# A change to a kernel

A Trainium2 kernel in raw Bass. Each change is traced through the code before it is run; then its result is given, and at the end why.

## The inputs

From the reference program:

~~~python
D_MODEL = 1024
BATCH = 1
SEQ = 512
DEPTH = 1
CHUNK = 64
EPS = 1e-6
ROPE_THETA = 10000.0
NEG_INF = -1e30
ATT_HEADS = 8
ATT_KV_HEADS = 2
ATT_HEAD_DIM = D_MODEL // ATT_HEADS
WINDOW = 128
WINDOW_CHUNKS = WINDOW // CHUNK
RET_HEADS = D_MODEL // 256
RET_QK_DIM = 256
RET_V_DIM = 512
PEER_HEADS = 8
N_KEYS = 128
N_EXPERTS = N_KEYS * N_KEYS
PEER_QUERY_DIM = 256
PEER_TOPK = 16
PEER_TOKEN_BLOCK = 128
PLE_DIM = 256
ATT_Q_W = ATT_HEADS * ATT_HEAD_DIM
ATT_KV_W = ATT_KV_HEADS * ATT_HEAD_DIM
RET_QK_W = RET_HEADS * RET_QK_DIM
RET_V_W = RET_HEADS * RET_V_DIM
IN_SPLITS = (ATT_Q_W, ATT_KV_W, ATT_KV_W, RET_QK_W, RET_QK_W, RET_V_W, RET_V_W, D_MODEL, D_MODEL)
IN_W = sum(IN_SPLITS)
kernel_name = "hybrid_swa_retention_peer_block"
_drawn_inputs = setup_inputs
def setup_inputs(seed: int = 0) -> dict:
    key = jax.random.key(seed)
    ks = jax.random.split(key, 20)
    f32 = jnp.float32
    nrm = lambda k, shape, scale: jax.random.normal(k, shape, f32) * scale
    gain = lambda k, shape: 1.0 + 0.02 * jax.random.normal(k, shape, f32)
    return {
        "x": nrm(ks[0], (BATCH, SEQ, D_MODEL), 1.0),
        "p": nrm(ks[1], (DEPTH, BATCH, SEQ, PLE_DIM), 1.0),
        "mix_norm": gain(ks[2], (DEPTH, D_MODEL)),
        "w_in": nrm(ks[3], (DEPTH, D_MODEL, IN_W), D_MODEL ** -0.5),
        "attn_sinks": nrm(ks[4], (DEPTH, ATT_HEADS), 1.0),
        "w_o_att": nrm(ks[5], (DEPTH, ATT_Q_W, D_MODEL), ATT_Q_W ** -0.5),
        "w_o_ret": nrm(ks[6], (DEPTH, RET_V_W, D_MODEL), RET_V_W ** -0.5),
        "w_out": nrm(ks[7], (DEPTH, D_MODEL, D_MODEL), D_MODEL ** -0.5),
        "ffn_norm": gain(ks[8], (DEPTH, D_MODEL)),
        "w_peer_query": nrm(ks[9], (DEPTH, D_MODEL, PEER_HEADS * PEER_QUERY_DIM), D_MODEL ** -0.5),
        "peer_sub_keys": nrm(ks[10], (DEPTH, 2, N_KEYS, PEER_QUERY_DIM // 2), (PEER_QUERY_DIM // 2) ** -0.5),
        "peer_down": nrm(ks[11], (DEPTH, N_EXPERTS, D_MODEL), D_MODEL ** -0.5),
        "peer_up": nrm(ks[12], (DEPTH, N_EXPERTS, D_MODEL), PEER_HEADS ** -0.5),
        "ple_norm": gain(ks[13], (DEPTH, D_MODEL)),
        "w_ple_gate": nrm(ks[14], (DEPTH, D_MODEL, D_MODEL), D_MODEL ** -0.5),
        "w_ple_proj": nrm(ks[15], (DEPTH, PLE_DIM, D_MODEL), PLE_DIM ** -0.5),
        "final_norm": gain(ks[16], (D_MODEL,)),
    }
def setup_inputs(seed=0):
    import zlib
    import numpy as np
    out = dict(_drawn_inputs(seed))
    spreads = {}
    factors = {'attn_sinks': 8.0, 'ple_norm': 38.508, 'final_norm': 8.173}
    for name, (base, spread) in spreads.items():
        noise = np.random.default_rng([zlib.crc32(name.encode()), seed]).standard_normal(out[name].shape)
        drawn = base * np.exp(spread * noise) if base else spread * noise
        out[name] = __import__('jax').numpy.asarray(drawn.astype(out[name].dtype))
    for name, factor in factors.items():
        out[name] = (out[name] * factor).astype(out[name].dtype)
    return out
~~~

## The kernel

This version passes the check below. Parts that the changes do not touch are left out, as marked.

~~~python
from contextlib import ExitStack
import numpy as np
import concourse.bass as bass
from concourse import mybir
F32 = mybir.dt.float32
F32R = mybir.dt.float32r
U32 = mybir.dt.uint32
ALU = mybir.AluOpType
ACT = mybir.ActivationFunctionType
AX_X = mybir.AxisListType.X
D, S, CHUNK, EPS = 1024, 512, 64, 1e-6
AH, AKV, ADH = 8, 2, 128
RH, RDK, RDV = 4, 256, 512
PH, NKEY, TOPK = 8, 128, 16
PLE = 256
NEG = -1e30
P = 128
KT = D // P
TT = S // P
LOWEST = -3.0e38
AQ0, AK0, AV0 = 0, AH * ADH, AH * ADH + AKV * ADH
RQ0 = AV0 + AKV * ADH
# ... lines 23 to 26 left out
UW = 1024
RAW = 4
RING = 8
FILLERS = [("gr", KT - 2), ("gr", KT - 1), ("ga", 0), ("ga", 1)]
# ... lines 31 to 52 left out
UNITS = weight_units()
NU = len(UNITS)
UNIT = {k: n for n, k in enumerate(UNITS)}
DN0, UP0 = UNIT[("dn", 0)], UNIT[("up", 0)]
LEAD = 5
# ... lines 58 to 77 left out
OUT = {k: n for n, k in enumerate(projection_outputs())}
LAST_UNIT = {}
# ... lines 80 to 90 left out
USED_AT = {}
# ... lines 92 to 100 left out
S_AT = [sum(S - P * i for i in range(j)) for j in range(TT)]
SMALL = 3 * P + 4 * KT + AH + 2 * NKEY
SCRATCH = 15104
TD = S - P
TDT = TD // P
TG = 32
NTG = TD // TG
JQ = 4
STEP = 8
FIRST_Z = 8
AHEAD = 2
RAW_Q = 4
NPAIR = PH * TOPK
U_SLOTS = 4
V_SLOTS = 6
PLAIN_HEADS = 4
DOTS_DECODE, DOTS_HEAD = 2, 15
DOTS_EXP, DOTS_SELECT, DOTS_START = 6, 4, 8
DOTS_EARLY = (PH - 1) * DOTS_DECODE + (PH - PLAIN_HEADS) * DOTS_HEAD + DOTS_EXP + DOTS_SELECT
DOT_QUADS = (1, 4, 6, 9, 12, 14)
AXPY_LAG = 8
FETCH_PACE = ((0, 3), (4, 5), (6, 6), (21, 16), (25, 21), (40, 31), (44, 36), (59, 46), (61, 49), (76, 59),
              (78, 62), (88, 67))
def fetch_down_at(n):
    if n < DOTS_EARLY + 4:
        for (n0, e0), (n1, e1) in zip(FETCH_PACE, FETCH_PACE[1:]):
            if n < n1:
                return DN0 + e0 + (e1 - e0) * (n - n0) // (n1 - n0)
    if n < DOTS_EARLY + DOTS_START:
        return DN0 + 73 + (n - DOTS_EARLY - 4) * 2 // 3
    j, r = divmod(n - DOTS_EARLY - DOTS_START, len(DOT_QUADS))
    return DN0 + STEP * (FIRST_Z + 1 + j) + 3 + r
def up_unit_of(n):
    return 15 * n // 16
FETCH_DOWN, FETCH_UP, ADD_UP_AT = {}, {}, {}
for _n in range(NPAIR):
    FETCH_DOWN.setdefault(fetch_down_at(_n), []).append(_n)
    FETCH_UP.setdefault(UP0 + LEAD + up_unit_of(_n), []).append(_n)
    ADD_UP_AT.setdefault(up_unit_of(_n) + AXPY_LAG, []).append(_n)
def block_program(nc, xT_d, w_d, small_d, rope_r_d, decay_d, rope_a_d, mask_d, pT_d, down_d, up_d, out_d):
    gate_d = nc.dram_tensor("gate_scratch", (NTG, P, NKEY * TG), F32, kind="Internal").ap()
    act_d = nc.dram_tensor("act_scratch", (NKEY // 2, P, 2 * TD), F32, kind="Internal").ap()
    x_d = nc.dram_tensor("x_scratch", (P, KT, S), F32, kind="Internal").ap()
    with ExitStack() as ctx:
        def sb(name, shape, dt=F32):
            return ctx.enter_context(nc.sbuf_tensor(name, shape, dt))
        def sem(name):
            return ctx.enter_context(nc.semaphore(name))
# ... lines 149 to 155 left out
        b_lo = sb("b_lo", [P, KT, S], F32R)
        small = sb("small", [P, SMALL])
        ident, ones = small[:, 0:128], small[:, 128:256]
# ... lines 159 to 163 left out
        scr = sb("scr", [P, SCRATCH])
        def cut(at, n):
            assert at + n <= SCRATCH, (at, n)
            return scr[:, at:at + n]
        def cut3(at, a, b):
            return cut(at, a * b).rearrange("p (a b) -> p a b", a=a)
        yacc = cut3(0, KT, S)
# ... lines 171 to 204 left out
        posf = cut(3200, 128).rearrange("p (t a k) -> p t a k", t=TT, a=2)
        pick = cut(0, 2048).rearrange("p (n j) -> p n j", j=TOPK)
        sel_s = cut(11776, 1024).rearrange("p (t a n) -> p t a n", t=TT, a=2)
        gate_s = cut(3584, 512).rearrange("p (t n) -> p t n", t=TT)
        expert_of = cut(14592, NPAIR).bitcast(U32)
        dots, gate_sparse, act_sparse = cut(14720, NPAIR), cut(14848, NPAIR), cut(14976, NPAIR)
        u_ring = xT.rearrange("p k t -> p (k t)").rearrange("p (r n) -> p r n", r=U_SLOTS)
        v_ring = cut3(6912, V_SLOTS, D)
        def v_slot(n):
            return v_ring[:, n % V_SLOTS, :]
        gsum = misc[:, 72:104]
        stage = cut(0, 8192).rearrange("p (b j t) -> p b j t", b=2, t=TG)
        gate_hi = b_lo[:, 7, 0:TD]
        gate_lo = cut3(8192, TDT, P)
        keysT = cut3(8704, 2, TD)
        onehots = [b[:, 0:6, :].rearrange("p a n -> p (a n)").rearrange("p (b n q k) -> p b n q k", b=2, q=4, n=3)
                   for b in (b_hi, b_lo)]
        def onehot(q, x, n):
            return onehots[q // 2 % 2][:, q % 2, n, x, :]
        act = cut3(13056, 4, TD)
        spare = xT.rearrange("p k t -> p (k t)")[:, 0:8 * TD]
        halves = [cut(0, 8 * TD), cut(8 * TD, 8 * TD), spare]
        gates = [x[:, 0:JQ * TD].rearrange("p (g j t) -> p g j t", g=NTG, j=JQ) for x in halves]
        acts = [x[:, JQ * TD:2 * JQ * TD].rearrange("p (j t) -> p j t", j=JQ) for x in halves]
        wgt = cut3(16 * TD, 2, TD)
        pT = cut3(10240, 2, S)
        y_tok = cut3(0, TT, D)
        pproj = [cut(at, S) for at in (*range(5632, 8704, S), *range(9728, 10752, S))]
        final = cut3(0, KT, S)
        bank = ctx.enter_context(nc.psum_tensor("bank", [P, 8, 512], F32))
# ... lines 235 to 238 left out
        def merged(m):
            return yacc[:, m, :] if m < 3 else bank[:, m, :]
# ... lines 241 to 272 left out
        sel_ready, selT_done = sem("sel_ready"), sem("selT_done")
        oh_compared, oh_ready, oh_used = sem("oh_compared"), sem("oh_ready"), sem("oh_used")
# ... lines 275 to 294 left out
        w_rounds = w_d[0:NU // RAW * RAW].rearrange("(r s) p n -> s r p n", s=RAW)
        gate_quads = gate_d.rearrange("g p (i b n) -> b i p g n", b=2, n=JQ * TG)
        act_quads = act_d.rearrange("(i b a) p n -> b i p a n", b=2, a=2)
        gate_pairs = gate_d.rearrange("(i b) p n -> b i p n", b=2)
        act_pairs = act_d.rearrange("(i a) p n -> a i p n", a=STEP // 2)
        def scattered(q):
            return bank[:, 2 + q % 2, :].rearrange("p (t j) -> p t j", t=4)
        keys_T = keysT.rearrange("p n (i b c) -> p n i b c", i=NTG // 2, b=2)
        gates_T = bank[:, 6:8, 0:TD].rearrange("p n (i b c) -> p n i b c", i=NTG // 2, b=2)
        iota_p = bank[:, 6, TD:S]
        idx_p = bank[:, 7, 0:P]
        h_tok = bank[:, 4:6, :].rearrange("p b n -> p (b n)")
        y_sparse = bank[:, 4:6, :].rearrange("p b n -> p (b n)")
        UP_BANKS = ((6, 7), (2, 3), (0, 1))
        YT_BANKS = (6, 7, 2, 3, 4, 5, 6, 7)
        def proj_bank(key):
            return bank[:, OUT[key] % 2, :]
        def wait_output(eng, key):
            eng.wait_ge(proj_done, OUT[key] + 1)
        def wait_used(eng, u):
            kind, e = UNITS[u]
            if kind == "dn":
                eng.wait_ge(z_done, e + 1)
            elif kind == "up":
                eng.wait_ge(up_done, e + 1)
            else:
                eng.wait_ge(proj_done, USED_AT[u] + 1)
        def free_of(key):
            return proj_free[OUT[key] % 2]
# ... lines 324 to 343 left out
        def _(pool):
            def lower(s):
                return nc.gpsimd.tensor_tensor(w_lo[:, s, :], raw[:, s % RAW, :], w_hi[:, s, :].bitcast(F32),
                                               ALU.subtract)
# ... lines 348 to 352 left out
            for u in range(first * RING, NU):
                pool.wait_ge(hi_done, u + 1)
                lower(u % RING).then_inc(lo_done, 1)
                for n in FETCH_DOWN.get(u, ()):
# ... lines 357 to 360 left out
                    if n % TOPK == 0:
                        pool.wait_ge(expert_ready, n // TOPK + 1)
                    if n >= U_SLOTS:
                        pool.wait_ge(dot_done, n - U_SLOTS + 1)
# ... lines 365 to 367 left out
                for n in FETCH_UP.get(u, ()):
                    if n == 0:
                        for b in range(2):
                            pool.wait_ge(gate_written[b], 16 * (NTG // 2))
                        pool.wait_ge(p_split, 2)
                    if n >= V_SLOTS:
# ... lines 374 to 378 left out
        def _(sc):
            ahead = [0]
            tiles = [0]
            def upper(u, u_mod):
                s = u_mod % RAW
                sc.wait_ge(landed[s], 4 * (u - s) + 16)
                if isinstance(u, int) and u >= RING:
                    wait_used(sc, u - RING)
                nc.scalar.activation(w_hi[:, u_mod, :], raw[:, s, :], ACT.Copy).then_inc(hi_done, 1)
            def run_ahead(u):
                while ahead[0] <= min(u, NU - 1):
                    upper(ahead[0], ahead[0] % RING)
                    ahead[0] += 1
            def output(key):
                run_ahead(LAST_UNIT[key] + 4)
                wait_output(sc, key)
                return proj_bank(key)
            def to_tile(key, func):
                src = output(key)
                z = tiles[0]
                tiles[0] += 1
                if z >= 2:
                    sc.wait_ge(tile_free, z - 1)
                ins = nc.scalar.activation(tile2[:, z % 2, :], src, func)
                ins.then_inc(tile_ready, 1)
                sc.wait_ge(tile_ready, z + 1)
                sc.sem_inc(free_of(key), 1)
            def swap_halves(r, dst):
                z = tile2[:, (tiles[0] - 1) % 2, :]
                for half in range(2):
                    at = slice(64 * half, 64 * half + 64)
                    other = slice(64 - 64 * half, 128 - 64 * half)
                    sc.dma_start(dst[at, r % 2, :], z[other]).then_inc(swapped[r % 2], 16)
            def square(r, k):
                if k >= 3:
                    sc.wait_ge(sq_used, (KT - 1) * r + k - 2)
                elif k > 0 and r > 0:
                    sc.wait_ge(sq_used, (KT - 1) * r)
                dst = sq[:, k % 2, :] if k else ssum_p if r < 2 else ssum
                nc.scalar.activation(dst, xT[:, k, :], ACT.Square).then_inc(sq_ready, 1)
            def gained_upper(r, k, dst):
                nc.scalar.activation(dst[:, k, :], xT[:, k, :], ACT.Copy,
                                     scale=gains[:, r, k:k + 1]).then_inc(u_hi_ready, 1)
            def root(r):
                sc.wait_ge(ms_ready, r + 1)
                nc.scalar.activation(rms4, rms4, ACT.Sqrt).then_inc(rms_ready, 1)
            def norm_upper(r, k):
                sc.wait_ge(normed_ready, KT * r + k + 1)
                nc.scalar.activation(h_hi[:, k, :], normed[:, k % 2, :], ACT.Copy).then_inc(h_hi_ready, 1)
# ... lines 428 to 442 left out
            def transposed_upper(i, cs):
                for c in cs:
                    sc.wait_ge(tr_done, 4 * i + c + 1)
                    nc.scalar.activation(b_hi[:, c, :], bank[:, 6 + c % 2, :], ACT.Copy).then_inc(b_hi_ready, 1)
            for i in range(RH):
# ... lines 448 to 455 left out
                for t in range(TT):
                    src = output(("rv", i, t))
                    if i > 0 and t == 0:
                        sc.wait_ge(y_done, TT * i)
                    nc.scalar.activation(r_v_hi[:, t, :], src, ACT.Copy).then_inc(rv_hi_ready, 1)
                    if i > 0 and t == 0:
                        transposed_upper(i - 1, (2, 3))
                for t in range(TT):
                    src = output(("rg", i, t))
                    nc.scalar.activation(r_g[:, t, :], src, ACT.Silu).then_inc(rg_ready, 1)
                    sc.wait_ge(rg_ready, TT * i + t + 1)
                    sc.sem_inc(free_of(("rg", i, t)), 1)
# ... lines 468 to 473 left out
            for t in range(TT):
                src = output(("av", t))
                nc.scalar.activation(a_v[:, t, :], src[:, 0:AKV * ADH], ACT.Copy).then_inc(av_ready, 1)
                sc.wait_ge(av_ready, t + 1)
                sc.sem_inc(free_of(("av", t)), 1)
# ... lines 479 to 522 left out
            def key_scores(m):
                sc.wait_ge(ks_done, m + 1)
                if m >= 8:
                    sc.wait_ge(s12_free, m - 7)
                nc.scalar.activation(s12[:, m % 8].rearrange("p t k -> p (t k)"), bank[:, 2 + m % 2, :],
                                     ACT.Copy).then_inc(s12_ready, 1)
# ... lines 529 to 539 left out
            for m in range(RAW_Q, 2 * PH):
                src = output(("pq", m))
                sc.wait_ge(ks_done, m - 1)
                nc.scalar.activation(tile2[:, m % 2, :], src, ACT.Copy).then_inc(qp_ready, 1)
                sc.wait_ge(qp_ready, m + 1)
                sc.sem_inc(free_of(("pq", m)), 1)
                key_scores(m - 1)
            key_scores(2 * PH - 1)
            run_ahead(DN0 + LEAD - 1)
            def gelu(i, c):
                e = STEP * i + c
                u = DN0 + LEAD + e
                if isinstance(i, int) and i == 0:
                    upper(u, u % RING)
                else:
                    sc.wait_ge(z_done, e - (RING - LEAD - 1))
                    upper(u, (DN0 + LEAD + c) % RING)
                sc.wait_ge(z_done, e + 1)
                if c % 2 == 0 and not (isinstance(i, int) and STEP * i + c < 4):
                    sc.wait_ge(act_written[c // 2 % 2], 32 * i + 16 * (c // 4))
                nc.scalar.activation(act[:, c % 4, :], bank[:, c % 2, 0:TD], ACT.Gelu_apprx_tanh).then_inc(act_ready, 1)
                if c % 2 == 1:
                    sc.wait_ge(act_ready, e + 1)
                    sc.dma_start(act_pairs[c // 2][i], act[:, c % 4 - 1:c % 4 + 1, :].rearrange("p a t -> p (a t)")).then_inc(
                        act_written[c // 2 % 2], 16)
            def stage_gates(j, q):
                b, t = q // (TG // 4), 4 * (q % (TG // 4))
                if t == 0 and not isinstance(j, int):
                    sc.wait_ge(gate_written[b], 16 * j)
                sc.wait_ge(oh_used, 16 * j + (q + 1))
                nc.scalar.activation(stage[:, b, :, t:t + 4].rearrange("p j t -> p t j"), scattered(q),
                                     ACT.Copy).then_inc(stage_ready, 1)
            def store_gates(j, b):
                sc.wait_ge(stage_ready, 16 * j + 8 * (b + 1))
                sc.dma_start(gate_pairs[b][j], stage[:, b].rearrange("p j t -> p (j t)")).then_inc(gate_written[b], 16)
            def gelu_turn(i):
                for c in range(STEP):
                    gelu(i, c)
            def read_back(h):
                (i, b), r = divmod(h, 2), h % 3
                sc.dma_start(gates[r].rearrange("p g j t -> p g (j t)"), gate_quads[b][i]).then_inc(gate_landed[r], 16)
                for par in range(2):
                    sc.wait_ge(act_written[par], 32 * i + 16 * (b + 1))
                sc.dma_start(acts[r].rearrange("p (a j) t -> p a (j t)", a=2), act_quads[b][i]).then_inc(acts_landed[r], 16)
            def gate_turn(j):
                for c in range(STEP):
                    stage_gates(j, 2 * c)
                    gelu(j + (FIRST_Z + 1), c)
                    stage_gates(j, 2 * c + 1)
                    if c == 1 and not isinstance(j, int):
                        store_gates(j - 1, 1)
                    if c == 5:
                        store_gates(j, 0)
            gelu_turn(0)
            with sc.Fori(1, FIRST_Z - 1) as i:
                gelu_turn(i)
            for c in range(STEP):
                if c == 3:
                    sc.wait_ge(top_ready, 1)
                    nc.scalar.activation(gate_s.rearrange("p t n -> p (t n)"), gate_s.rearrange("p t n -> p (t n)"),
                                         ACT.Exp).then_inc(gexp_ready, 1)
                gelu(FIRST_Z - 1, c)
            for c in range(STEP):
                if c == 0:
                    sc.wait_ge(selT_done, 1)
                    for n in range(2):
                        nc.scalar.activation(keysT[:, n, :], bank[:, 2 + n, 0:TD], ACT.Copy).then_inc(keysT_ready, 1)
                gelu(FIRST_Z, c)
            gate_turn(0)
            sc.dma_start(pT[:, :, :], pT_d).then_inc(p_landed, 16)
            with sc.Fori(1, NTG // 2) as j:
                gate_turn(j)
            store_gates(NTG // 2 - 1, 1)
            sc.wait_ge(p_landed, 16)
            sc.wait_ge(oh_used, TD // 4)
            for k in range(2):
                nc.scalar.activation(b_hi[:, 6 + k, :], pT[:, k, :], ACT.Copy).then_inc(p_hi_ready, 1)
            def weight_upper(e, c):
                sc.wait_ge(wgt_ready, e + 1)
                if not isinstance(e, int) or e >= 4:
                    sc.wait_ge(up_done, e - 3)
                nc.scalar.activation(b_hi[:, c % 4, 0:TD], wgt[:, c % 2, :], ACT.Copy).then_inc(wgt_hi_ready, 1)
            def up_turn(i):
                last = i == NKEY // STEP - 1
                for c in range(STEP):
                    e = STEP * i + c
                    upper(UP0 + LEAD + e, (UP0 + LEAD + e) % RING)
                    if not last or c + AHEAD < STEP:
                        weight_upper(e + AHEAD, (c + AHEAD) % STEP)
                    if c % JQ == JQ - 1 and e // JQ + 3 < NKEY // JQ:
                        sc.wait_ge(wgt_ready, e + 1)
                        read_back(e // JQ + 3)
            for c in range(STEP):
# ... lines 633 to 636 left out
                if c == 2:
                    for b in range(2):
                        sc.wait_ge(gate_written[b], 16 * (NTG // 2))
                    read_back(0)
                    read_back(1)
# ... lines 642 to 644 left out
            for i in range(NKEY // STEP - 1):
                up_turn(i)
            sc.wait_ge(wgt_ready, NKEY - STEP)
            sc.dma_start(xT[:, :, :], x_d).then_inc(x_back, 16)
            up_turn(NKEY // STEP - 1)
            ahead[0] = UP0 + NKEY + LEAD
            def evict(t, b, at):
                nc.scalar.activation(y_tok[:, t, at], bank[:, b, :], ACT.Copy).then_inc(y_act_ready, 1)
            sc.wait_ge(wgt_ready, NKEY)
            sc.wait_ge(axpy_done, NPAIR)
# ... lines 655 to 661 left out
            def embed(m):
                src = output(("pp", m))
                nc.scalar.activation(pproj[m], src, ACT.Copy).then_inc(pproj_ready, 1)
                sc.wait_ge(pproj_ready, m + 1)
                sc.sem_inc(free_of(("pp", m)), 1)
# ... lines 667 to 685 left out
        def _(pe):
            def mm3(out, a_hi, a_lo, c_hi, c_lo, first, last):
                nc.tensor.matmul(out, a_hi, c_hi, start=first, stop=False)
                nc.tensor.matmul(out, a_hi, c_lo, start=False, stop=False)
                return nc.tensor.matmul(out, a_lo, c_hi, start=False, stop=last)
            def bank_free(key):
                n = OUT[key]
                if n >= 2:
                    pe.wait_ge(proj_free[n % 2], n // 2)
            def columns(key, r_hi, r_lo, kt=KT, u=None, at=0, width=P, tiles=None, spread_at=None):
                u = UNIT[key] if u is None else u
                pe.wait_ge(lo_done, u + 1)
# ... lines 698 to 722 left out
            def add_up(r):
                pe.wait_ge(sq_used, (KT - 1) * (r + 1))
                for t in range(TT):
                    ins = nc.tensor.matmul(bank[:, 7, t:t + 1], ssum[:, P * t:P * t + P], ones[:, 0:1],
                                           start=True, stop=True)
                ins.then_inc(ss_done, 1)
            def spread(r):
                pe.wait_ge(inv_ready, r + 1)
                for t in range(TT):
                    ins = nc.tensor.matmul(bank[:, 7, P * t:P * t + P], inv4[:, t:t + 1].to_broadcast([P, P]), ident,
                                           start=True, stop=True)
                ins.then_inc(spread_done, 1)
            def transposes(i, cs):
                pe.wait_ge(gn_done, TT * (i + 1))
                for c in cs:
                    n = 4 * i + c
                    if n >= 2:
                        pe.wait_ge(b_ready, n - 1)
                    for t in range(TT):
                        ins = nc.tensor.transpose(bank[:, 6 + c % 2, P * t:P * t + P],
                                                  r_g[:, t, P * c:P * c + P], ident)
                    ins.then_inc(tr_done, 1)
            def retention_out(i):
                pe.wait_ge(b_ready, 4 * (i + 1))
                for m in range(KT):
                    columns(("wor", i, m), b_hi, b_lo, kt=4, u=UNIT[("wor", 4 * i + m // 2)],
                            at=P * (m % 2), width=2 * P)
# ... lines 750 to 845 left out
            def key_scores(m):
                pe.wait_ge(qp_ready, m + 1)
                if m >= 2:
                    pe.wait_ge(s12_ready, m - 1)
                for t in range(TT):
                    ins = nc.tensor.matmul(bank[:, 2 + m % 2, P * t:P * t + P], tile2[:, m % 2, P * t:P * t + P],
                                           sub_keys[:, m % 2, :], start=True, stop=True)
                ins.then_inc(ks_done, 1)
# ... lines 854 to 869 left out
            key_scores(2 * PH - 1)
            def down(i, c, halfway=None):
                e = STEP * i + c
                pe.wait_ge(lo_done, e + (DN0 + 1))
                if isinstance(i, int) and i == 0 and c < 2:
                    pe.wait_ge(proj_free[c], (OUT[("pp", 0)] + 1 - c) // 2)
                else:
                    pe.wait_ge(act_ready, e - 1)
                s = (DN0 + c) % RING
                for k in range(KT):
                    if k == KT // 2 and halfway is not None:
                        halfway()
                    ins = mm3(bank[:, c % 2, 0:TD], w_hi[:, s, P * k:P * k + P], w_lo[:, s, P * k:P * k + P],
                              h_hi[:, k, 0:TD], h_lo[:, k, 0:TD], k == 0, k == KT - 1)
                ins.then_inc(z_done, 1)
            def down_turn(i):
                for c in range(STEP):
                    down(i, c)
            def scatter(j, q):
                pe.wait_ge(oh_ready, 16 * j + (q + 1))
                if not (isinstance(j, int) and 16 * j + q < 2):
                    pe.wait_ge(stage_ready, 16 * j + (q - 1))
                else:
                    pe.wait_ge(keysT_ready, 2)
                for x in range(4):
                    for n in (1, 2):
                        ins = nc.tensor.matmul(scattered(q)[:, x, :], onehot(q, x, 0), onehot(q, x, n),
                                               start=n == 1, stop=n == 2)
                ins.then_inc(oh_used, 1)
            def scatter_turn(j):
                for c in range(STEP):
                    down(j + (FIRST_Z + 1), c, halfway=lambda: scatter(j, 2 * c))
                    scatter(j, 2 * c + 1)
            down_turn(0)
            with pe.Fori(1, FIRST_Z) as i:
                down_turn(i)
            pe.wait_ge(s12_ready, 2 * PH)
            pe.wait_ge(sel_ready, 1)
            for t in range(TDT):
                for a in range(2):
                    nc.tensor.transpose(bank[:, 2 + a, P * t:P * t + P], sel_s[:, t, a, :], ident)
                nc.tensor.transpose(bank[:, 6, P * t:P * t + P], gate_hi.bitcast(F32)[:, P * t:P * t + P], ident)
                ins = nc.tensor.transpose(bank[:, 7, P * t:P * t + P], gate_lo[:, t, :], ident)
            ins.then_inc(selT_done, 1)
            down_turn(FIRST_Z)
            scatter_turn(0)
            with pe.Fori(1, NTG // 2) as j:
                scatter_turn(j)
            down_turn(NKEY // STEP - 1)
            pe.wait_ge(stage_ready, TD // 4)
            def up(i, c):
                e = STEP * i + c
                pe.wait_ge(lo_done, e + (UP0 + 1))
                pe.wait_ge(wgt_split, e + 1)
# ... lines 924 to 936 left out
            def up_turn(i):
                for c in range(STEP):
                    up(i, c)
# ... lines 940 to 952 left out
            def embed(m):
                columns(("pp", m), b_hi[:, 6:8], b_lo[:, 4:6], kt=2, u=UNIT[("pp", m // 4)], at=P * (m % 4),
                        width=4 * P)
# ... lines 956 to 965 left out
        def _(ve):
            steps = [0]
            tiles = [0]
            def step(ins):
                steps[0] += 1
                ins.then_inc(dve_step, 1)
                ve.wait_ge(dve_step, steps[0])
            counts = {}
            def mark(ins, signal):
                counts[signal.name] = counts.get(signal.name, 0) + 1
                ins.then_inc(signal, 1)
                ve.wait_ge(signal, counts[signal.name])
            tt, ts, stt = nc.vector.tensor_tensor, nc.vector.tensor_scalar, nc.vector.scalar_tensor_tensor
            done = [0]
            def dot():
                n = done[0]
                done[0] += 1
                if n == 0:
                    ve.wait_ge(htok_done, 1)
                ve.wait_ge(u_landed[n % U_SLOTS], 16 * (n // U_SLOTS + 1))
                row = u_ring[:, n % U_SLOTS, :]
                stt(out=row, in0=row, scalar=1.0, in1=h_tok, op0=ALU.mult, op1=ALU.mult,
                    accum_out=dots[:, n:n + 1]).then_inc(dot_done, 1)
            def together(instructions, more=False):
                for ins in instructions:
                    steps[0] += 1
                    ins().then_inc(dve_step, 1)
                if more:
                    dot()
                ve.wait_ge(dve_step, steps[0])
            def gained_lower(r, k, lo, hi):
                ve.wait_ge(u_hi_ready, KT * r + k + 1)
                stt(out=lo[:, k, :], in0=xT[:, k, :], scalar=gains[:, r, k:k + 1], in1=hi[:, k, :].bitcast(F32),
                    op0=ALU.mult, op1=ALU.subtract).then_inc(u_ready, 1)
            def add_square(r, k):
                if k > 0:
                    ve.wait_ge(sq_ready, KT * r + k + 1)
                    if k > 1:
                        ve.wait_ge(sq_used, (KT - 1) * r + k - 1)
                    total = ssum if r >= 2 else ssum_p
                    tt(ssum if k == KT - 1 else total, total, sq[:, k % 2, :], ALU.add).then_inc(sq_used, 1)
            def norm_scale(r):
                ve.wait_ge(ss_done, r + 1)
                mark(ts(rms4, bank[:, 7, 0:TT], 1.0 / D, EPS, ALU.mult, ALU.add), ms_ready)
                ve.wait_ge(rms_ready, r + 1)
                mark(nc.vector.reciprocal(inv4, rms4), inv_ready)
                ve.wait_ge(spread_done, r + 1)
                step(nc.vector.tensor_copy(rrms, bank[:, 7, :]))
            def norm(r, between):
                def scale(k):
                    mark(stt(out=normed[:, k % 2, :], in0=xT[:, k, :], scalar=gains[:, r, k:k + 1], in1=rrms_p,
                             op0=ALU.mult, op1=ALU.mult), normed_ready)
                scale(0)
                for k in range(KT):
                    if k + 1 < KT:
                        scale(k + 1)
                    ve.wait_ge(h_hi_ready, (KT * (r + 1) if r else 0) + k + 1)
                    mark(tt(h_lo[:, k, :], normed[:, k % 2, :], h_hi[:, k, :].bitcast(F32), ALU.subtract), h_ready)
                    if k in between:
                        between[k]()
            def next_tile():
                z = tiles[0]
                tiles[0] += 1
                ve.wait_ge(tile_ready, z + 1)
                return tile2[:, z % 2, :]
            def begin_pair(i, key, dst):
                z = proj_bank(key)
                wait_output(ve, key)
                if i == 0:
                    step(tt(z, z, rrms, ALU.mult))
                together([lambda: tt(dst[:, 0, :], z, rope_r[:, 0, :], ALU.mult),
                          lambda: tt(dst[:, 1, :], z, rope_r[:, 1, :], ALU.mult)])
                ve.sem_inc(free_of(key), 1)
            def end_pair(i, key, dst):
                z = proj_bank(key)
                wait_output(ve, key)
                if i == 0:
                    step(tt(z, z, rrms, ALU.mult))
                together([lambda: tt(r_prod1, z, rope_r[:, 1, :], ALU.mult),
                          lambda: tt(r_prod2, z, rope_r[:, 0, :], ALU.mult)])
                ve.sem_inc(free_of(key), 1)
                together([lambda: tt(dst[:, 0, :], dst[:, 0, :], r_prod1, ALU.subtract),
                          lambda: tt(dst[:, 1, :], dst[:, 1, :], r_prod2, ALU.add)])
                ve.sem_inc(rot_ready, 1)
            def rotate(r, dst):
                z = next_tile()
                ve.wait_ge(swapped[r % 2], 32 * (r // 2 + 1))
                step(tt(prod, (k_swap if r < AKV else q_swap)[:, r % 2, :], rope_a[:, 1, :], ALU.mult))
                step(tt(dst, z, rope_a[:, 0, :], ALU.mult))
                step(tt(dst, dst, prod, ALU.add))
                ve.sem_inc(tile_free, 1)
                ve.sem_inc(arot_done, 1)
            def transposed_lower(i, cs):
                for c in cs:
                    ve.wait_ge(b_hi_ready, 4 * i + c + 1)
                    mark(tt(b_lo[:, c, :], bank[:, 6 + c % 2, :], b_hi[:, c, :].bitcast(F32), ALU.subtract), b_ready)
            def add_retention(i):
                for m in range(KT):
                    key = ("wor", i, m)
                    wait_output(ve, key)
                    if i == 0:
                        ins = nc.vector.tensor_copy(yacc[:, m, :], proj_bank(key))
                    else:
                        ins = tt(yacc[:, m, :], proj_bank(key), yacc[:, m, :], ALU.add)
                    mark(ins, yacc_ready)
                    ve.sem_inc(free_of(key), 1)
            def gate_retention(m):
                z = next_tile()
                mark(tt(yacc[:, m, :], yacc[:, m, :], z, ALU.mult), tile_free)
# ... lines 1075 to 1180 left out
            def scaled_query(m):
                key = ("pq", m)
                wait_output(ve, key)
                if m >= 2:
                    ve.wait_ge(ks_done, m - 1)
                mark(tt(tile2[:, m % 2, :], proj_bank(key), rrms, ALU.mult), qp_ready)
                ve.sem_inc(free_of(key), 1)
            norm_scale(1)
            scaled_query(0)
            step(nc.vector.tensor_copy(iota_p, iota))
            norm(1, {2: lambda: scaled_query(1), 6: lambda: scaled_query(2)})
            scaled_query(RAW_Q - 1)
            def best(lists, more=False):
                def each(f):
                    together([lambda a=a: f(*a) for a in lists], more)
                each(lambda src, rest, v, p: nc.vector.max(v[:, 0:8], src))
                each(lambda src, rest, v, p: nc.vector.max_index(p[:, 0:8], v[:, 0:8], src))
                each(lambda src, rest, v, p: nc.vector.match_replace(rest, v[:, 0:8], src, LOWEST))
                each(lambda src, rest, v, p: nc.vector.max(v[:, 8:16], rest))
                each(lambda src, rest, v, p: nc.vector.max_index(p[:, 8:16], v[:, 8:16], rest))
            def decode(h):
                more = h > 0
                at = slice(TOPK * h, TOPK * h + TOPK)
                sel = sel_s[:, :, :, at]
                together([lambda: ts(posu[:, :, 0, :], pos[:, :, h, :], 4, None, ALU.logical_shift_right),
                          lambda: ts(posu[:, :, 1, :], pos[:, :, h, :], TOPK - 1, None, ALU.bitwise_and),
                          lambda: nc.vector.tensor_copy(idx_p.rearrange("p (t a k) -> p t a k", t=TT, a=2),
                                                        idx[:, :, 2 * h:2 * h + 2, :])])
                step(nc.vector.tensor_copy(posf, posu))
                together([lambda: tt(pick, posf.rearrange("p t a k -> p (t a k)").unsqueeze(2).to_broadcast([P, P, TOPK]),
                                     iota_p[:, 0:TOPK].unsqueeze(1).to_broadcast([P, P, TOPK]), ALU.is_equal)], more)
                p4 = pick.rearrange("p (n k) j -> p n k j", k=TOPK)
                i4 = idx_p.rearrange("p (n j) -> p n j", j=TOPK).unsqueeze(2).to_broadcast([P, 2 * TT, TOPK, TOPK])
                together([lambda: tt(p4, p4, i4, ALU.mult)], more)
                step(nc.vector.tensor_reduce(sel.rearrange("p t a k -> p (t a) k"), p4, AX_X, ALU.add))
                mark(stt(out=expert_of[:, at], in0=sel[:, TDT, 0, :], scalar=float(NKEY), in1=sel[:, TDT, 1, :],
                         op0=ALU.mult, op1=ALU.add), expert_ready)
            for m in range(2 * PH):
                if m >= 2 * PLAIN_HEADS and m % 2 == 0:
                    decode(m - 2 * PLAIN_HEADS)
                    if m < 2 * PH - 2:
                        decode(m - 2 * PLAIN_HEADS + 1)
                ve.wait_ge(s12_ready, m + 1)
                best([(s12[:, m % 8, t, :], taken[:, t, 0:P], val[:, t, m, :], idx[:, t, m, :]) for t in range(TT)],
                     m >= 2 * PLAIN_HEADS)
                ve.sem_inc(s12_free, 1)
                if m % 2 == 1:
                    h = m // 2
                    together([lambda t=t: tt(cand[:, t, :].rearrange("p (a b) -> p a b", a=TOPK),
                                             val[:, t, m - 1, :].unsqueeze(2).to_broadcast([P, TOPK, TOPK]),
                                             val[:, t, m, :].unsqueeze(1).to_broadcast([P, TOPK, TOPK]), ALU.add)
                              for t in range(TT)])
                    best([(cand[:, t, :], taken[:, t, :], top[:, t, h, :], pos[:, t, h, :]) for t in range(TT)],
                         h >= PLAIN_HEADS)
            decode(PH - 1)
            def next_dots(n):
                for _ in range(n):
                    dot()
            g4 = gate_s.rearrange("p t (h k) -> p (t h) k", h=PH)
            top3 = top.rearrange("p t h k -> p (t h) k")
            mark(tt(g4, top3, top3[:, :, 0:1].to_broadcast([P, TT * PH, TOPK]), ALU.subtract), top_ready)
            next_dots(DOTS_EXP)
            ve.wait_ge(gexp_ready, 1)
            step(nc.vector.tensor_reduce(gsum, g4, AX_X, ALU.add))
            step(nc.vector.reciprocal(gsum, gsum))
            step(tt(g4, g4, gsum.unsqueeze(2).to_broadcast([P, TT * PH, TOPK]), ALU.mult))
            step(nc.vector.tensor_copy(gate_hi, gate_s[:, 0:TDT].rearrange("p t n -> p (t n)")))
            step(nc.vector.tensor_copy(gate_sparse, gate_s[:, TDT, :]))
            mark(tt(gate_lo.rearrange("p t n -> p (t n)"), gate_s[:, 0:TDT].rearrange("p t n -> p (t n)"),
                    gate_hi.bitcast(F32), ALU.subtract), sel_ready)
            next_dots(DOTS_SELECT)
            ve.wait_ge(selT_done, 1)
            ve.wait_ge(keysT_ready, 2)
            quads = TG // 4
            def four(x, j, q):
                c = 4 * (q % quads)
                return x[:, :, j, q // quads, c:c + 4].unsqueeze(3).to_broadcast([P, 2, 4, P])
            def compare(j, q):
                if not (isinstance(j, int) and 16 * j + q < 4):
                    ve.wait_ge(oh_used, 16 * j + (q - 3))
                tt(onehot(q, slice(0, 4), slice(0, 3, 2)), iota_p.unsqueeze(1).unsqueeze(1).to_broadcast([P, 2, 4, P]),
                   four(keys_T, j, q), ALU.is_equal).then_inc(oh_compared, 1)
            def times_gate(j, q):
                ve.wait_ge(oh_compared, 16 * j + (q + 1))
                col = onehot(q, slice(0, 4), 2).bitcast(F32).unsqueeze(1).to_broadcast([P, 2, 4, P])
                tt(onehot(q, slice(0, 4), slice(1, 3)), col, four(gates_T, j, q), ALU.mult).then_inc(oh_ready, 1)
            def one_hots(j):
                last = j == NTG // 2 - 1
                for q in range(2 * quads):
                    if q + 1 < 2 * quads:
                        compare(j, q + 1)
                    elif not last:
                        compare(j + 1, 0)
                    times_gate(j, q)
                    if j == 0 and q == 2:
                        next_dots(DOTS_START)
                    if q in DOT_QUADS:
                        dot()
            compare(0, 0)
            for j in range(NTG // 2):
                one_hots(j)
            ve.wait_ge(oh_used, TD // 4)
            for k in range(2):
                ve.wait_ge(p_hi_ready, k + 1)
                mark(tt(b_lo[:, 4 + k, :], pT[:, k, :], b_hi[:, 6 + k, :].bitcast(F32), ALU.subtract), p_split)
            def axpy(n):
                ve.wait_ge(v_landed[n % V_SLOTS], 16 * (n // V_SLOTS + 1))
                a = act_sparse[:, n:n + 1]
                if n == 0:
                    ins = ts(y_sparse, v_slot(n), a, None, ALU.mult)
                else:
                    ve.wait_ge(axpy_done, n)
                    ins = stt(out=y_sparse, in0=v_slot(n), scalar=a, in1=y_sparse, op0=ALU.mult, op1=ALU.add)
                ins.then_inc(axpy_done, 1)
            def weigh(e):
# ... lines 1296 to 1311 left out
                tt(b_lo[:, c % 4, 0:TD], wgt[:, c % 2, :], b_hi[:, c % 4, 0:TD].bitcast(F32),
                   ALU.subtract).then_inc(wgt_split, 1)
            for e in range(NKEY):
                weigh(e)
            def evict(t, b, at):
                nc.vector.tensor_copy(y_tok[:, t, at], bank[:, b, :]).then_inc(y_dve_ready, 1)
            ve.wait_ge(axpy_done, NPAIR)
            evict(TDT, 5, slice(512, 1024))
# ... lines 1320 to 1351 left out
    def rope(dim):
        inv = (f(1.0) / np.power(f(10000.0), np.arange(0, dim, 2, dtype=f) / f(dim))).astype(f)
        ang = np.arange(S, dtype=f)[None, :] * inv[:, None]
        return np.cos(ang).astype(f), np.sin(ang).astype(f)
# ... lines 1356 to 1373 left out
def kernel(**inputs):
# ... lines 1375 to 1379 left out
    def by_columns(w, first, n):
        return w[:, first:first + P * n].reshape(KT, P, n, P).transpose(2, 1, 0, 3).reshape(n, P, UW)
    wor = a["w_o_ret"][0].reshape(RH, 4, P, 4, 2 * P).transpose(0, 3, 2, 1, 4).reshape(4 * RH, P, UW)
    down = a["peer_down"][0].reshape(P, NKEY, KT, P).transpose(1, 3, 2, 0).reshape(NKEY, P, UW)
# ... lines 1384 to 1397 left out
    def to_columns(x, tiles):
        return np.ascontiguousarray(x.reshape(S, tiles, P).transpose(2, 1, 0))
# ... lines 1400 to 1410 left out
    args = [nc.dram_tensor(k, v.shape, F32, kind="ExternalInput").ap() for k, v in arrays.items()]
    args.append(nc.dram_tensor("outT", (P, KT, S), F32, kind="ExternalOutput").ap())
# ... lines 1413 to 1416 left out
~~~

## The check

Each version is built for the chip and then run in the instruction-level simulator with its race detector on. The run must end, and the outputs must be finite and agree with the reference within bounds. A version can fail by a data race, a semaphore race, a deadlock, NaN or inf, wrong values, a read of memory that it has not written, or a refusal by the build. The simulator fills memory that was never written with NaN and refuses most reads of bytes that still belong to an earlier tile.

## Change 1, to the kernel above

~~~diff
--- before.py
+++ after.py
@@ -114,22 +114,19 @@
 U_SLOTS = 4
 V_SLOTS = 6
 PLAIN_HEADS = 4
-DOTS_DECODE, DOTS_HEAD = 2, 15
-DOTS_EXP, DOTS_SELECT, DOTS_START = 6, 4, 8
+DOTS_DECODE, DOTS_HEAD = 2, 13
+DOTS_EXP, DOTS_SELECT, DOTS_START = 6, 4, 4
 DOTS_EARLY = (PH - 1) * DOTS_DECODE + (PH - PLAIN_HEADS) * DOTS_HEAD + DOTS_EXP + DOTS_SELECT
-DOT_QUADS = (1, 4, 6, 9, 12, 14)
+DOT_QUADS = tuple(range(1, TG // 2, 2))
 AXPY_LAG = 8
-FETCH_PACE = ((0, 3), (4, 5), (6, 6), (21, 16), (25, 21), (40, 31), (44, 36), (59, 46), (61, 49), (76, 59),
-              (78, 62), (88, 67))
+EARLY_FETCH = (9, 9, 10, 10, 11, 11, 13, 13, 14, 14, 15, 16, 16, 17, 20, 20, 21, 21, 22, 24, 24, 26, 27, 29, 30, 30, 31,
+               31, 32, 33, 33, 36, 36, 37, 37, 38, 40, 40, 42, 43, 45, 45, 46, 46, 47, 48, 49, 49, 52, 52, 53, 53, 54,
+               55, 56, 58, 59, 59, 60, 60, 62, 62, 63, 65, 65, 66, 67, 67, 69, 69, 72, 72, 73, 73, 74, 74,
+               75, 75, 76, 76, 77, 77, 77, 78)
 def fetch_down_at(n):
-    if n < DOTS_EARLY + 4:
-        for (n0, e0), (n1, e1) in zip(FETCH_PACE, FETCH_PACE[1:]):
-            if n < n1:
-                return DN0 + e0 + (e1 - e0) * (n - n0) // (n1 - n0)
-    if n < DOTS_EARLY + DOTS_START:
-        return DN0 + 73 + (n - DOTS_EARLY - 4) * 2 // 3
-    j, r = divmod(n - DOTS_EARLY - DOTS_START, len(DOT_QUADS))
-    return DN0 + STEP * (FIRST_Z + 1 + j) + 3 + r
+    if n < len(EARLY_FETCH):
+        return DN0 + EARLY_FETCH[n]
+    return DN0 + STEP * FIRST_Z + 10 + n - DOTS_EARLY - DOTS_START
 def up_unit_of(n):
     return 15 * n // 16
 FETCH_DOWN, FETCH_UP, ADD_UP_AT = {}, {}, {}
@@ -214,11 +211,10 @@
             return v_ring[:, n % V_SLOTS, :]
         gsum = misc[:, 72:104]
         stage = cut(0, 8192).rearrange("p (b j t) -> p b j t", b=2, t=TG)
-        gate_hi = b_lo[:, 7, 0:TD]
-        gate_lo = cut3(8192, TDT, P)
         keysT = cut3(8704, 2, TD)
-        onehots = [b[:, 0:6, :].rearrange("p a n -> p (a n)").rearrange("p (b n q k) -> p b n q k", b=2, q=4, n=3)
+        onehots = [b[:, 0:4, :].rearrange("p a n -> p (a n)").rearrange("p (b n q k) -> p b n q k", b=2, q=4, n=2)
                    for b in (b_hi, b_lo)]
+        gated = [cut3(at, 4, P) for at in (11264, 11776, 12288, 9600)]
         def onehot(q, x, n):
             return onehots[q // 2 % 2][:, q % 2, n, x, :]
         act = cut3(13056, 4, TD)
@@ -300,7 +296,7 @@
         def scattered(q):
             return bank[:, 2 + q % 2, :].rearrange("p (t j) -> p t j", t=4)
         keys_T = keysT.rearrange("p n (i b c) -> p n i b c", i=NTG // 2, b=2)
-        gates_T = bank[:, 6:8, 0:TD].rearrange("p n (i b c) -> p n i b c", i=NTG // 2, b=2)
+        gates_T = bank[:, 6, 0:TD].rearrange("p (i b c) -> p i b c", i=NTG // 2, b=2)
         iota_p = bank[:, 6, TD:S]
         idx_p = bank[:, 7, 0:P]
         h_tok = bank[:, 4:6, :].rearrange("p b n -> p (b n)")
@@ -892,9 +888,8 @@
                 else:
                     pe.wait_ge(keysT_ready, 2)
                 for x in range(4):
-                    for n in (1, 2):
-                        ins = nc.tensor.matmul(scattered(q)[:, x, :], onehot(q, x, 0), onehot(q, x, n),
-                                               start=n == 1, stop=n == 2)
+                    ins = nc.tensor.matmul(scattered(q)[:, x, :], onehot(q, x, 0).bitcast(F32), gated[q % 4][:, x, :],
+                                           start=True, stop=True)
                 ins.then_inc(oh_used, 1)
             def scatter_turn(j):
                 for c in range(STEP):
@@ -908,8 +903,7 @@
             for t in range(TDT):
                 for a in range(2):
                     nc.tensor.transpose(bank[:, 2 + a, P * t:P * t + P], sel_s[:, t, a, :], ident)
-                nc.tensor.transpose(bank[:, 6, P * t:P * t + P], gate_hi.bitcast(F32)[:, P * t:P * t + P], ident)
-                ins = nc.tensor.transpose(bank[:, 7, P * t:P * t + P], gate_lo[:, t, :], ident)
+                ins = nc.tensor.transpose(bank[:, 6, P * t:P * t + P], gate_s[:, t, :], ident)
             ins.then_inc(selT_done, 1)
             down_turn(FIRST_Z)
             scatter_turn(0)
@@ -1190,14 +1184,14 @@
             step(nc.vector.tensor_copy(iota_p, iota))
             norm(1, {2: lambda: scaled_query(1), 6: lambda: scaled_query(2)})
             scaled_query(RAW_Q - 1)
-            def best(lists, more=False):
-                def each(f):
-                    together([lambda a=a: f(*a) for a in lists], more)
-                each(lambda src, rest, v, p: nc.vector.max(v[:, 0:8], src))
-                each(lambda src, rest, v, p: nc.vector.max_index(p[:, 0:8], v[:, 0:8], src))
-                each(lambda src, rest, v, p: nc.vector.match_replace(rest, v[:, 0:8], src, LOWEST))
-                each(lambda src, rest, v, p: nc.vector.max(v[:, 8:16], rest))
-                each(lambda src, rest, v, p: nc.vector.max_index(p[:, 8:16], v[:, 8:16], rest))
+            def best(lists, more=0):
+                def each(f, dot_after):
+                    together([lambda a=a: f(*a) for a in lists], dot_after)
+                each(lambda src, rest, v, p: nc.vector.max(v[:, 0:8], src), more > 0)
+                each(lambda src, rest, v, p: nc.vector.max_index(p[:, 0:8], v[:, 0:8], src), more > 1)
+                each(lambda src, rest, v, p: nc.vector.match_replace(rest, v[:, 0:8], src, LOWEST), more > 2)
+                each(lambda src, rest, v, p: nc.vector.max(v[:, 8:16], rest), more > 3)
+                each(lambda src, rest, v, p: nc.vector.max_index(p[:, 8:16], v[:, 8:16], rest), more > 4)
             def decode(h):
                 more = h > 0
                 at = slice(TOPK * h, TOPK * h + TOPK)
@@ -1222,7 +1216,7 @@
                         decode(m - 2 * PLAIN_HEADS + 1)
                 ve.wait_ge(s12_ready, m + 1)
                 best([(s12[:, m % 8, t, :], taken[:, t, 0:P], val[:, t, m, :], idx[:, t, m, :]) for t in range(TT)],
-                     m >= 2 * PLAIN_HEADS)
+                     4 if m >= 2 * PLAIN_HEADS else 0)
                 ve.sem_inc(s12_free, 1)
                 if m % 2 == 1:
                     h = m // 2
@@ -1231,7 +1225,7 @@
                                              val[:, t, m, :].unsqueeze(1).to_broadcast([P, TOPK, TOPK]), ALU.add)
                               for t in range(TT)])
                     best([(cand[:, t, :], taken[:, t, :], top[:, t, h, :], pos[:, t, h, :]) for t in range(TT)],
-                         h >= PLAIN_HEADS)
+                         5 if h >= PLAIN_HEADS else 0)
             decode(PH - 1)
             def next_dots(n):
                 for _ in range(n):
@@ -1243,27 +1237,25 @@
             ve.wait_ge(gexp_ready, 1)
             step(nc.vector.tensor_reduce(gsum, g4, AX_X, ALU.add))
             step(nc.vector.reciprocal(gsum, gsum))
-            step(tt(g4, g4, gsum.unsqueeze(2).to_broadcast([P, TT * PH, TOPK]), ALU.mult))
-            step(nc.vector.tensor_copy(gate_hi, gate_s[:, 0:TDT].rearrange("p t n -> p (t n)")))
+            mark(tt(g4, g4, gsum.unsqueeze(2).to_broadcast([P, TT * PH, TOPK]), ALU.mult), sel_ready)
             step(nc.vector.tensor_copy(gate_sparse, gate_s[:, TDT, :]))
-            mark(tt(gate_lo.rearrange("p t n -> p (t n)"), gate_s[:, 0:TDT].rearrange("p t n -> p (t n)"),
-                    gate_hi.bitcast(F32), ALU.subtract), sel_ready)
             next_dots(DOTS_SELECT)
             ve.wait_ge(selT_done, 1)
             ve.wait_ge(keysT_ready, 2)
             quads = TG // 4
-            def four(x, j, q):
+            def four_keys(j, q):
                 c = 4 * (q % quads)
-                return x[:, :, j, q // quads, c:c + 4].unsqueeze(3).to_broadcast([P, 2, 4, P])
+                return keys_T[:, :, j, q // quads, c:c + 4].unsqueeze(3).to_broadcast([P, 2, 4, P])
             def compare(j, q):
                 if not (isinstance(j, int) and 16 * j + q < 4):
                     ve.wait_ge(oh_used, 16 * j + (q - 3))
-                tt(onehot(q, slice(0, 4), slice(0, 3, 2)), iota_p.unsqueeze(1).unsqueeze(1).to_broadcast([P, 2, 4, P]),
-                   four(keys_T, j, q), ALU.is_equal).then_inc(oh_compared, 1)
+                tt(onehot(q, slice(0, 4), slice(0, 2)), iota_p.unsqueeze(1).unsqueeze(1).to_broadcast([P, 2, 4, P]),
+                   four_keys(j, q), ALU.is_equal).then_inc(oh_compared, 1)
             def times_gate(j, q):
                 ve.wait_ge(oh_compared, 16 * j + (q + 1))
-                col = onehot(q, slice(0, 4), 2).bitcast(F32).unsqueeze(1).to_broadcast([P, 2, 4, P])
-                tt(onehot(q, slice(0, 4), slice(1, 3)), col, four(gates_T, j, q), ALU.mult).then_inc(oh_ready, 1)
+                c = 4 * (q % quads)
+                gate = gates_T[:, j, q // quads, c:c + 4].unsqueeze(2).to_broadcast([P, 4, P])
+                tt(gated[q % 4], onehot(q, slice(0, 4), 1).bitcast(F32), gate, ALU.mult).then_inc(oh_ready, 1)
             def one_hots(j):
                 last = j == NTG // 2 - 1
                 for q in range(2 * quads):
~~~

### Trace

1. Hunks in order.
 - Constants: `DOTS_HEAD` 15 to 13, `DOTS_START` 8 to 4, `DOT_QUADS` six entries to eight. `EARLY_FETCH` and a linear tail replace `FETCH_PACE`. These feed `FETCH_DOWN`, so the Pool waits `expert_ready` and `dot_done` and the signal `u_landed` all move.
 - Buffers: `gate_hi` and `gate_lo` go, `onehots` shrinks to n=2 over `b[:, 0:4]`, and `gated` is four [P, 4, 128] pieces of `scr`.
 - `gates_T` is bank 6 only.
 - `scatter`: one fp32 matmul per x instead of two.
 - Transposes: `gate_s` goes into bank 6 and bank 7 is dropped.
 - `best` takes a count of dots, 4 or 5.
 - `sel_ready` moves to the g4 multiply, and the hi/lo split goes.
 - `compare` and `times_gate` write the new layouts.

2. Do the dots still total 128? `decode(1..7)` gives 7*2 = 14. `best` on s12 for m = 8..15 gives `more > 0` to `more > 3`, 4 each, so 32. `best` on cand for h = 4..7 gives 5 each, so 20. That makes 66, and 32 + 20 = 4*13 agrees with `DOTS_HEAD`. Then come 6 (exp) and 4 (select), so `DOTS_EARLY` is 76, plus `DOTS_START` 4 = 80. TD = 384, NTG = 12, six turns of 8 quads = 48. The sum is 128 = NPAIR.

3. Length of `EARLY_FETCH`: the rows hold 27, 26, 23 and 8 entries, 84 in all. At n = 84 the tail gives 64 + 10 + 84 - 80 = 78, after entry 83 = 78, so it stays monotone. At n = 127 it gives 121, inside the 128 down units.

4. Does the tail hold in the steady state? Take dot n = 80 + 8j + r at q = 2r + 1, fetched at unit DN0 + n - 6. `gelu(i, c)` makes unit DN0 + 5 + e, so this one needs e = n - 11 = 72 + 8j + (r - 3). Before that stands `stage_gates(j, 2(r-3))`, needing `oh_used` 16j + 2r - 5, whose one-hots the DVE made earlier. In the other direction, the fetch of n + 4 stands after unit DN0 + n - 2 and waits for dot n. Dot n needs scatters up to (j, 2r - 2), in `down` of e = n - 9, whose lo exists. No cycle arises here.

5. Is the early table reachable as well? ScalarE converts units in program order: `run_ahead(DN0 + LEAD - 1)`, then `gelu` with `u = DN0 + LEAD + e`. In the block for `FIRST_Z - 1` = 7, c = 0, 1, 2 are e = 56, 57, 58, making units DN0+61, 62, 63. At c == 3, before `gelu(7, 3)`, stands `sc.wait_ge(top_ready, 1)`. So nothing above DN0+63 is converted until `top_ready` rises.

6. What precedes `top_ready` on the VectorE? `mark(tt(g4, top3, ...), top_ready)` follows `decode(PH - 1)`, so all 66 dots, 0 to 65, stand before it. Each dot begins with `ve.wait_ge(u_landed[n % U_SLOTS], 16 * (n // U_SLOTS + 1))`, which holds the whole VectorE stream.

7. Where are dots 62 to 65 fetched? Row three starts at index 53: 55, 56, 58, 59, 59, 60, 60, 62, 62, 63 are indices 53 to 62. Then 65, 65, 66 are indices 63, 64, 65. Dot 62 is at DN0+63, the last unit available. Dot 63 is at DN0+65.

8. Can the Pool reach DN0+65 anyway? Its loop says `pool.wait_ge(hi_done, u + 1)` before `lower`, and the fetches of u come after it. At u = DN0+64 it needs `hi_done` DN0+65, while ScalarE stopped with DN0+64 increments (units 0 to DN0+63). Unit DN0+64 belongs to `gelu(7, 3)`, DN0+65 to `gelu(7, 4)`, both behind the `top_ready` wait. The Pool stops, and fetch 63 is never issued.

9. Which dot is 63? The last ones before `top_ready` are five in the cand `best` of h = 7 (59 to 63), then two in `decode(7)` (64, 65). Dot 63 waits `u_landed[3]` >= 16*16 = 256, with fetches 3, 7, ..., 59 having given 240. The VectorE stops. The cycle is: ScalarE on `top_ready`, VectorE on `u_landed[3]`, Pool on `hi_done`. No timing avoids it, since each wait is met only by a later instruction of the next engine.

10. Did the earlier pace respect this limit, as a check on the counting? There 14 + 60 = 74 dots stood before `top_ready`. n = 73 gives 49 + 10*12//15 = 57, at most 63. For `sel_ready`, n = 79 gives 62 + 5*1//10 = 62, at most 68. Both limits held, which agrees with the reading of the gates.

11. Second gate, for completeness. `sc.wait_ge(selT_done, 1)` precedes `gelu(8, 0)`, so units up to DN0+68 exist. Dots 66 to 71 precede `sel_ready`, and the PE transposes wait for it. Indices 68 and 69 are unit 69, and 70 and 71 are unit 72. The same cycle would close here even if the first did not.

12. Is `gated[q % 4]` overwritten while the PE reads it? `compare(j, q)` waits `oh_used` 16j + q - 3, so scatter q - 4 is done. The one-hots also have four slots. Piece 11776 overlaps `sel_s`, but `ve.wait_ge(selT_done, 1)` precedes the first write. `v_ring` overlaps as well, and its first fetch waits for `gate_written`. Whether unseen names lie at 9600 or 11264 is in left-out lines.

13. `sel_ready` now rises before `gate_sparse` is copied. PE transposes and the VectorE both only read `gate_s`, and the mark waits for the multiply. The `gates_T` broadcasts are [P, 4, 128] on both sides. The matmul takes fp32 on both operands: one-hots bitcast, `gated` F32. No fault there.

14. Weighing: the arithmetic changes and buffers hold as far as printed. The retimed table places fetches 63, 64 and 65 behind ScalarE's wait for `top_ready`, which itself needs those dots. This is certain on every schedule and stands before any one-hot work. The left-out lines (projection_outputs, weight_units, constants) cannot move it, as all indices are relative to DN0. The forecast is a hang with ScalarE, VectorE and Pool waiting on one another.

Verdict before the run: it deadlocks (chance of passing: 4 in 100).

### Result

The version deadlocked.

~~~text
DeadlockException: Deadlock detected!
simulate(): machine quiescent with 55 timeline(s) still parked — deadlock:
  core 0 I-12997: parked on SemWait { wait: SyncWait { sync_type: semaphore, id: 183, ant_name: Some("u_landed3"), wait_mode: sem_ge_imm, wait_value: Some(256), wait_reg: None }, receive_overhead_ns: 7 }
  core 0 I-14705: parked on SemWait { wait: SyncWait { sync_type: semaphore, id: 105, ant_name: Some("lo_done"), wait_mode: sem_ge_reg, wait_value: None, wait_reg: Some("SP_tmp_68") }, receive_overhead_ns: 0 }
  core 0 I-2903: parked on SemWait { wait: SyncWait { sync_type: semaphore, id: 165, ant_name: Some("top_ready"), wait_mode: sem_ge_imm, wait_value: Some(1), wait_reg: None }, receive_overhead_ns: 8 }
[cut]
~~~

## Trying a fix

Steps 5 to 9 hold: `u_landed3` at 256 is dot 63's wait, beside the parked `top_ready`; the list is cut. `EARLY_FETCH` must put entries up to 65 at 63 or below and, against step 11's second gate, entries up to 71 at 68 or below.

~~~diff
--- before.py
+++ after.py
@@ -122,5 +122,5 @@
 EARLY_FETCH = (9, 9, 10, 10, 11, 11, 13, 13, 14, 14, 15, 16, 16, 17, 20, 20, 21, 21, 22, 24, 24, 26, 27, 29, 30, 30, 31,
                31, 32, 33, 33, 36, 36, 37, 37, 38, 40, 40, 42, 43, 45, 45, 46, 46, 47, 48, 49, 49, 52, 52, 53, 53, 54,
-               55, 56, 58, 59, 59, 60, 60, 62, 62, 63, 65, 65, 66, 67, 67, 69, 69, 72, 72, 73, 73, 74, 74,
+               55, 56, 58, 59, 59, 60, 60, 62, 62, 63, 63, 63, 63, 67, 67, 68, 68, 68, 68, 73, 73, 74, 74,
                75, 75, 76, 76, 77, 77, 77, 78)
 def fetch_down_at(n):
~~~

The row keeps 23 entries and its order. Fetch 65 follows `lower` of DN0+63 and waits for dot 61; fetch 71 follows DN0+68 and waits for dot 67. Neither needs a later conversion. Dots 72 to 75 may use units up to DN0+76 and use DN0+74 at most; dots 77 to 80 may use units up to DN0+78 and use DN0+77 at most. The risk is a fault the hang hid, such as `gated` at 9600 or 11264 overlapping a left-out buffer. Chance of passing: 85 in 100.

The patched version passed the check.

The run confirms that lowering seven `EARLY_FETCH` entries cures the hang and that nothing hidden behind it fails the check; the patched version was not run on a chip. All other hunks of the change stay. Given up is some lead of `lower`: Pool now waits for dot 61 within unit DN0+63 and for dot 67 within DN0+68. Fetches 65 and 71 sit exactly on their limits. No run tested the second gate alone.

## Why change 1 failed

The rule that decides is the code's own: a wait is met only if its increment can be issued without passing that wait. The old pace kept the fetches for both gates at units that ScalarE makes before each wait, as step 10 counts for `top_ready` and `sel_ready`. A chip would hang too; the Trainium skill's page on debugging hangs lists unsatisfiable semaphore waits as a cause.

The trace in hindsight. Steps 5 to 9 decided it and hold. Step 4 is inexact at the start of turn 0: the table, not the n - 6 formula, fetches dots 80 to 83, at units 77, 77, 77 and 78, and `next_dots(DOTS_START)` at `q == 2` places dot 80 there, not at q = 1. The slip does not touch the cycle, which closes earlier. Step 11's second cycle is real in the code but was not run, as the first stops earlier; the patched version has neither, with fetches 68 to 71 at unit 68. Step 12 left possible neighbours at 9600 and 11264 open, resting on left-out lines; the pass of the patched version found no fault there.

To carry over. When a change retimes fetches that a third engine issues by unit number, or moves the dots that consume them, compare each fetch's unit with the last unit that ScalarE makes before a wait which itself needs the consuming dot. Do this for every such gate, here among others `top_ready`, `selT_done` and the `oh_used` waits of `stage_gates`.
